# A change to a kernel

A Trainium2 kernel in raw Bass. Each change is traced through the code before it is run; then its result is given, and at the end why.

## The inputs

From the reference program:

~~~python
D_MODEL = 1024
BATCH = 1
SEQ = 256
DEPTH = 2
GRID_W = 64
CTX_LEN = 256
N_MIXERS = 3
MIX_CONV = 0
MIX_ATTN = 1
MIX_MLSTM = 2
NORM_EPS = 1e-6
FFN_HIDDEN = 2816
CONV_WIDTH = 3
ATTN_HEAD_DIM = 128
ATTN_Q_HEADS = D_MODEL // ATTN_HEAD_DIM
ATTN_KV_HEADS = 2
ATTN_GROUP = ATTN_Q_HEADS // ATTN_KV_HEADS
ATTN_Q_DIM = ATTN_Q_HEADS * ATTN_HEAD_DIM
ATTN_KV_DIM = ATTN_KV_HEADS * ATTN_HEAD_DIM
ATTN_QKV_DIM = ATTN_Q_DIM + 2 * ATTN_KV_DIM
Q_BLOCK = 128
ROPE_THETA = 10000.0
MLSTM_HEADS = 4
MLSTM_DV = D_MODEL // MLSTM_HEADS
MLSTM_DK = MLSTM_DV // 2
MLSTM_CHUNK = 64
MLSTM_KD = MLSTM_HEADS * MLSTM_DK
MLSTM_N_GATES = 4 * MLSTM_HEADS
MLSTM_KVG_DIM = MLSTM_KD + D_MODEL + MLSTM_N_GATES
MLSTM_IN_DIM = MLSTM_KVG_DIM + MLSTM_KD + D_MODEL
N_MEM = 256
D_MIX = D_MODEL
SB_HEADS = 8
SB_HEAD_DIM = (D_MIX // 2) // SB_HEADS
SB_WIDTH = SB_HEADS * SB_HEAD_DIM
SB_BLOCK = 128
RET_HEADS = 4
RET_HEAD_DIM = (D_MIX // 2) // RET_HEADS
RET_WIDTH = RET_HEADS * RET_HEAD_DIM
def setup_inputs(seed=0):
    out = dict(first_inputs(seed))
    for name, value in second_inputs(seed + 1).items():
        if name != "x":
            out[name + "_2"] = value
    return out
def setup_inputs(seed=0):
    import zlib
    import numpy as np
    out = dict(_drawn_inputs(seed))
    spreads = {}
    factors = {'attn_q_g': 6.551,
     'attn_k_g': 6.704,
     'mix_norm_2': 3.548,
     'sb_norm_2': 4.801,
     'ret_norm_2': 5.603,
     'xa_norm_2': 8.0,
     'mem_norm_2': 7.642,
     'peer_norm_2': 8.139,
     'final_norm_2': 32.161}
    for name, (base, spread) in spreads.items():
        noise = np.random.default_rng([zlib.crc32(name.encode()), seed]).standard_normal(out[name].shape)
        drawn = base * np.exp(spread * noise) if base else spread * noise
        out[name] = jnp.asarray(drawn.astype(out[name].dtype))
    for name, factor in factors.items():
        out[name] = (out[name] * factor).astype(out[name].dtype)
    return out
~~~

## The kernel

This version passes the check below. Parts that the changes do not touch are left out, as marked.

~~~python
from contextlib import ExitStack, contextmanager
import numpy as np
P = 128
D = 1024
KD = D // P
TOK = 256
F = 2816
KF = F // P
SLOTS = 4
MOD_UNITS = 144
MOD_TILE = [3, 0, 4, 5, 1, 6, 2, 7]
MOD_BY_PE, MOD_BY_DVE = (1, 4, 6), (0, 2, 3, 5, 7)
EARLY = 2 * KD
LATE_PAIRS = (MOD_UNITS - EARLY) // 2
# ... lines 15 to 22 left out
HD = 128
QH, KVH = 8, 2
SBH, SBD = 8, 64
RH = 4
XH = 4
PH, PK, NK = 8, 16, 128
SPAN = 384
CTX, LAT = slice(0, TOK), slice(TOK, 2 * TOK)
# ... lines 31 to 46 left out
LAYER_VECS = 40
# ... lines 48 to 64 left out
    def next(self, k=1):
        self.n += k
        return self.at(self.n)
# ... lines 68 to 84 left out
def two_blocks(nc, io):
# ... lines 86 to 90 left out
    with ctx:
        def sb(name, cols, dt=f32):
# ... lines 93 to 105 left out
        layer_vecs = sb("layer_vecs", LAYER_VECS)
# ... lines 107 to 119 left out
            def take(self, name, cols, dt=f32, **dims):
                start, self.at = self.at, self.at + cols
                assert self.at <= self.end, (name, self.at - self.end)
                tile = nc.alloc_sbuf_tensor_at(name, [P, cols], dt, offset=region + 4 * start)[:, :]
                if dims:
                    (k, n), = dims.items()
                    tile = tile.rearrange(f"p ({k} t) -> p {k} t", **{k: n})
                return tile
# ... lines 128 to 134 left out
        def arena(first=0):
            return Area(arena_at + first, arena_cols - first)
# ... lines 137 to 141 left out
        x1 = area.take("x1", KD * 512, k=KD)
        h1 = area.take("h1", KD * 512, k=KD)
        squares1 = h1
# ... lines 145 to 169 left out
        av = area.take("av", 4 * 256, c=4)
        area.at += AHEAD
        ao_hi = area.take("ao_hi", QH * TOK, f32r, k=QH)
        ao_lo = area.take("ao_lo", QH * TOK, f32r, k=QH)
        area = arena()
        x2 = area.take("x2", KD * TOK, k=KD)
        h2 = area.take("h2", KD * TOK, k=KD)
        squares2 = h2
        squares0 = arena(KD * TOK * 3).take("squares0", KD * TOK, k=KD)
        area.at += AHEAD
        mixed_hi = area.take("mixed_hi", KD * TOK, f32r, k=KD)
        mixed_lo = area.take("mixed_lo", KD * TOK, f32r, k=KD)
# ... lines 182 to 192 left out
        stick = area.take("stick", SBH * SPAN)
        decayed = area.take("decayed", RH * SPAN)
        heads_o = area.take("heads_o", 4 * TOK, c=4)
# ... lines 196 to 202 stand in the diff
        x_k = arena(base).take("x_k", KD * TOK, k=KD)
        x_v = arena(z_at).take("x_v", 2 * D, s=2)
        area = arena(z_at + SBH * SPAN)
        x_q = area.take("x_q", KD * TOK, k=KD)
        area.at += AHEAD
        x_o_hi = area.take("x_o_hi", KD * TOK, f32r, k=KD)
        x_o_lo = area.take("x_o_lo", KD * TOK, f32r, k=KD)
        area = arena(base)
# ... lines 211 to 230 left out
        h2_hi = h2_area.take("h2_hi", KD * TOK, f32r, k=KD)
        h2_lo = h2_area.take("h2_lo", KD * TOK, f32r, k=KD)
# ... lines 233 to 260 left out
        after = P * len(MIX_CONSTS)
# ... lines 262 to 266 left out
        ps = [ps_pairs[n // 2][:, n % 2 * 512:(n % 2 + 1) * 512] for n in range(8)]
# ... lines 268 to 272 left out
        def by_halves(tile):
            return tile.rearrange("p (a t) -> p a t", a=2)
        def unpaired(bank):
# ... lines 276 to 283 stand in the diff
        def gain_col(layer, sub, tile, stream):
            c = ((layer * 3 + sub) * KD + tile) * 2 + stream
            return gain[:, c:c + 1]
# ... lines 287 to 291 left out
        unit_used = sem("unit_used")
        for name in [
# ... lines 294 to 299 left out
            "split",
# ... lines 301 to 326 left out
        S = sems
# ... lines 328 to 331 left out
        def _(sp):
# ... lines 333 to 364 left out
            sp.dma_start(x1[:, :, CTX], io["ctx"]).then_inc(x_loaded, 16)
            sp.dma_start(x1[:, :, LAT], io["x"]).then_inc(x_loaded, 16)
# ... lines 367 to 378 left out
            for n in range(4):
# ... lines 380 to 385 left out
                for half in range(2):
                    begun = SLOTS if n == half == 0 else 0
# ... lines 388 to 390 left out
            for layer in range(LAYERS):
# ... lines 392 to 401 left out
                def acts_load(pair, slot, stored=1):
                    if stored:
                        sp.wait_ge(S[f"spilled{slot}"], spilled[slot].next(16 * stored))
                    sp.dma_start(acts_in[:, 2 * slot:2 * slot + 2, :], acts_dram[pair]).then_inc(S[f"acts_back{slot}"], 16)
# ... lines 406 to 423 left out
            for half, ready in enumerate(("left_ready", "right_ready")):
                sp.wait_ge(S[ready], 2)
# ... lines 426 to 454 left out
        def _(pe):
# ... lines 456 to 458 left out
            def take():
                slot = unit.n % SLOTS
                pe.wait_ge(S["low_ready"], unit.next())
                return [part[:, slot * UNIT:(slot + 1) * UNIT] for part in (high, low)]
# ... lines 463 to 466 left out
            def paired3(out, a, b, start, stop, **more):
                return product3(pairs_of(out), a, [in_pairs(part) for part in b], start, stop, **more)
# ... lines 469 to 488 left out
            def pair(hi, lo):
                return lambda k: (hi[:, k, :], lo[:, k, :])
            def pair_rows(hi, lo):
                return lambda k, s: (hi[:, k, s * P:(s + 1) * P], lo[:, k, s * P:(s + 1) * P])
            def wait(name, k=1):
                pe.wait_ge(S[name], T[name].next(k))
# ... lines 495 to 526 left out
            def project_first(outs, rhs, per_tile=1):
                w = [take() for _ in outs]
                def parts(n, k):
                    return [part[:, k * P:(k + 1) * P] for part in w[n]], [in_pairs(part) for part in rhs[n](k)]
                banks = [pairs_of(out) for out in outs]
                for k in range(KD // 2):
                    wait("normed", per_tile)
# ... lines 534 to 537 left out
                    wait("split")
# ... lines 539 to 541 left out
                T["normed"].next(per_tile * (KD - KD // 2))
                for n in range(len(outs)):
                    for k in range(KD // 2, KD):
                        if n == 0:
                            wait("split")
# ... lines 547 to 566 left out
            def down_tiles(cols):
# ... lines 568 to 571 left out
                rhs = pair(up_hi, up_lo) if t == 512 else pair(up3_hi, up3_lo)
                def tile(o, ready=None):
                    wait("residual_added")
                    for k0, nk in DOWN:
                        project(ps[4 + o % 2][:, 0:t], rhs, nk, k0, HALF, ready)
                for o in range(4):
                    tile(o, None if o else hidden_tile)
# ... lines 579 to 587 stand in the diff
            def project_couple(outs, rhs, ready):
                w = [take() for _ in outs]
                def tiles(n, ks):
                    for k in ks:
                        if n == 0:
                            ready(k)
                        mm = paired3(outs[n], [part[:, k * P:(k + 1) * P] for part in w[n]], rhs(k), k == 0, k == KD - 1)
                    return mm
                for n in range(len(outs)):
                    tiles(n, range(KD - 1))
                for n in range(len(outs)):
                    tiles(n, (KD - 1,)).then_inc(unit_used, 1)
            def to_sbuf(n, rhs, t, fresh=False, rows=0, between=None, ready=None):
# ... lines 601 to 607 left out
                for u in range(4 * fresh, n):
                    if u >= 4:
                        pe.wait_ge(S["evacuated"], T["evacuated"].at(first + u - 3))
                    if not ready or u >= 2:
# ... lines 612 to 620 left out
            def scores(items, q, k, nk, keys):
                def score(n):
                    h, qt = items[n]
                    for j in range(nk):
# ... lines 625 to 631 stand in the diff
                    for kt in range(key_tiles):
                        mm = pe.transpose(ps[2 + n % 2][:, kt * P:(kt + 1) * P], probs[:, n % 2, kt * P:(kt + 1) * P], ident)
                    mm.then_inc(S["flipped"], 1)
                def weigh_values(n):
                    h = items[n][0]
                    wait("flip_copied")
                    if n >= 2:
                        wait("split")
                    for o in range(n_out):
                        for kt in range(key_tiles):
                            mm = pe.matmul(ps[4 + n % 2][:, o * P:(o + 1) * P], v(h, o, kt),
                                           probs_t[:, n % 2, kt * P:(kt + 1) * P], start=(kt == 0),
                                           stop=(kt == key_tiles - 1))
                    mm.then_inc(S["pv_ready"], 1)
                count = len(items)
                for n in range(count + 3):
                    if scored <= n < count:
                        score(n)
                    if n >= 3:
# ... lines 651 to 656 stand in the diff
            for s in range(2):
                for half in range(2):
                    col = s * D + half * 512
                    mm = pe.matmul(ps[2 + 2 * s + half][:, :], ones_row, cond_row[:, col:col + 512], start=True, stop=True)
# ... lines 661 to 758 left out
            project_rows([ps[2 + s][:, 0:KVH * HD] for s in range(4)], pair_rows(h1_hi, h1_lo), KVH * HD, between=last_queries)
            T["evacuated"].next(4)
            wait("head_ready", 2)
            items = [(h, qt) for h in range(QH) for qt in range(2)]
            score = scores(items, lambda h, j, qt: q_heads[:, h, qt * P:(qt + 1) * P], lambda h, j: qk[:, 4 + h // 4, :], 1, 512)
# ... lines 764 to 772 stand in the diff
            def layer_sums():
                wait("gathered")
                pe.wait_ge(S["squared"], T["squared"].value())
# ... lines 776 to 780 left out
            for layer in range(LAYERS):
                def tile_scaled(k):
                    wait("normed")
                    wait("split")
                def between_first(u, first):
                    if u == 1:
                        layer_sums()
                    if u == 2:
                        norm_scale(whole, alone=False)
# ... lines 790 to 799 left out
                def memory_keys(c, bank):
                    project(ps[bank][:, 0:TOK], pair(mem_hi, mem_lo))
# ... lines 802 to 805 left out
                def memory_values(half, banks):
                    project_rows([ps[n][:, :] for n in banks], pair_rows(mem_hi, mem_lo), 512)
                    T["evacuated"].next(2)
                wait("mix_loaded", 16)
                for hd in range(SBH):
                    if hd >= 4:
                        wait("z_copied")
                    part = slice(hd % 2 * SBD, (hd % 2 + 1) * SBD)
                    q, k = sb_q[part, hd // 2, :], sb_k[part, hd // 2, :]
# ... lines 815 to 821 stand in the diff
                wait("z_copied", 4)
                for hd in range(SBH):
                    wait("stick_in")
# ... lines 825 to 895 left out
                out_tiles(pair(mixed_hi, mixed_lo), TOK, gained=True)
                items = [(hd, qt) for hd in range(XH) for qt in range(2)]
                score = scores(items, lambda hd, j, qt: x_q[:, 2 * hd + j, qt * P:(qt + 1) * P],
                               lambda hd, j: x_k[:, 2 * hd + j, :], 2, TOK)
                def between_queries(u, first):
                    if u == 4:
                        norm_sums(squares2, whole, alone=False)
                    if u >= 5:
                        pe.wait_ge(S["evacuated"], T["evacuated"].at(first + u))
# ... lines 905 to 913 stand in the diff
                for u in range(4):
                    for c in query_tiles(u):
                        if c == 15:
                            wait("tile_low", KD)
                        if c >= 4:
                            pe.wait_ge(S["split"], T["split"].at(split + c - 3))
# ... lines 920 to 923 left out
                    if u == 0:
                        norm_sums(squares2, whole, alone=False)
                    pe.wait_ge(S["split"], T["split"].at(split + 4 * u + 4))
# ... lines 927 to 1008 left out
        def _(act):
            T = tallies()
            all_t = list(T.values())
            def wait(name, k=1):
                act.wait_ge(S[name], T[name].next(k))
# ... lines 1014 to 1034 left out
            def residual_squares(x, sq, cols, units, table=True, gained=None):
                if table:
                    act.preload_act_table_set("sqrt_and_others")
                for o in range(KD):
                    first = x is x1 and o == KD - 1
                    used(units - first)
                    T["residual_added"].next()
                    act.wait_ge(S["residual_added"], T["residual_added"].value(2))
                    if gained:
                        hi, gain_at = gained
                        act.activation(hi[:, o, :], x[:, o, :], ACT.Copy, scale=gain_at(o))                            .then_inc(S["normed"], 1)
                    square(x, sq, o, cols, ps[7][:, TOK:2 * TOK] if sq is squares2 else None)
# ... lines 1047 to 1051 left out
            def shift(layer, sub, streams):
                wait("vectors_ready")
                for k in range(KD):
                    for cols, stream in streams:
                        wait("scaled")
# ... lines 1057 to 1066 stand in the diff
            def late_load(slot, pair):
                act.wait_ge(S["late_used"], T["late_used"].value(1))
                act.dma_start(late_raw[:, slot * 2 * UNIT:(slot + 1) * 2 * UNIT], io["mod_late"][pair])\
                    .then_inc(S[f"late_full{slot}"], 16)
            def activate_tiles(n, func, t, late=None, last=False):
                def tile(f, pair):
                    wait("unit_used")
                    wait("product_ready")
                    act.activation(by_halves(act_out[:, f % 2, 0:t]), unpaired(ps[f % 2][:, 0:t]), func).then_inc(S["activated"], 1)
                    if pair is not None:
                        late_load((late + f + 1) % 2, pair + 1)
# ... lines 1078 to 1086 left out
            def to_sbuf(outs, func=ACT.Copy, first=0):
                for u, out in enumerate(outs, first):
                    wait("unit_used")
                    act.activation(by_halves(out), unpaired(ps[u % 4][:, 0:out.shape[-1]]), func).then_inc(S["evacuated"], 1)
                    refill()
            def rows_to_sbuf(outs, units, bank=0):
                used(units)
                for s, out in enumerate(outs):
                    act.activation(out, ps[bank + s][:, 0:out.shape[-1]], ACT.Copy).then_inc(S["evacuated"], 1)
            def softmax_heads(items, scale, keys, out, n_out, ahead=None):
                def flip(n):
                    wait("flipped")
                    act.activation(probs_t[:, n % 2, 0:keys], ps[2 + n % 2][:, 0:keys], ACT.Copy)\
                        .then_inc(S["flip_copied"], 1)
                def result(n):
                    wait("pv_ready")
                    act.activation(out(*items[n]), ps[4 + n % 2][:, 0:n_out * P].rearrange("p (o t) -> p o t", o=n_out),
                                   ACT.Copy).then_inc(S["o_copied"], 1)
                def exponentials(n):
                    wait("max_ready")
                    act.activation(probs[:, n % 2, 0:keys], score_bank(n)[:, 0:keys], ACT.Exp,
                                   bias=stats[:, 2 + n % 2:3 + n % 2], scale=scale(n),
                                   accum_out=stats[:, 4 + n % 2:5 + n % 2]).then_inc(S["exp_ready"], 1)
                count = len(items)
                if ahead:
                    exponentials(0)
                    ahead()
                for n in range(count + 3):
                    if n >= 3:
                        result(n - 3)
                    if 2 <= n < count + 2:
                        flip(n - 2)
                    if n < count and not (ahead and n == 0):
                        exponentials(n)
# ... lines 1121 to 1130 left out
            act.activation(sum_row, ps[7][0:1, :], ACT.Copy).then_inc(S["row_kept"], 1)
# ... lines 1132 to 1137 left out
            two, one = [(CTX, 1), (LAT, 0)], [(LAT, 0)]
# ... lines 1139 to 1161 left out
            def heads_to_sbuf(parts, first):
                for u, (out, squared) in enumerate(parts):
# ... lines 1164 to 1166 left out
                    act.activation(by_halves(squared), bank, ACT.Square).then_inc(S["evacuated"], 1)
# ... lines 1168 to 1180 left out
            for s in range(4):
                act.activation(av[:, s, :], ps[2 + s][:, 0:KVH * HD], ACT.Copy).then_inc(S["evacuated"], 1)
            T["evacuated"].next(14)
            softmax_heads([(h, qt) for h in range(QH) for qt in range(2)], lambda n: head_inverse[:, 8 + n:9 + n], 512,
                          lambda h, qt: ao_hi[:, h:h + 1, qt * P:(qt + 1) * P], 1)
            residual_squares(x1, squares1, LAT, 1)
            act.wait_ge(loaded, 32)
            ffn(1, 2, LAT, one, (None, None), x2, squares0, (h2_hi, lambda k: vecs2[:, k:k + 1]))
            whole = slice(0, TOK)
            for layer in range(LAYERS):
                used(2)
                roots(whole)
                act.dma_start(mem_raw, io["mem"]).then_inc(S["mem_loaded"], 16)
                act.dma_start(tables_m, io["tables_m"]).then_inc(S["mix_loaded"], 16)
                used(6)
                wait("mem_loaded", 16)
                squares(mem_raw, mem_squares, whole, ps[7][:, TOK:2 * TOK])
# ... lines 1198 to 1204 stand in the diff
                    used(1)
                    wait("evacuated")
                    act.activation(r_g[:, c, :], r_g[:, c, :], ACT.Silu).then_inc(S["gate_ready"], 1)
                act.preload_act_table_set("natural_log_exp_and_others")
                for hd in range(SBH):
                    wait("z_ready")
                    act.activation(z[:, hd * SPAN:(hd + 1) * SPAN], ps[hd % 4][:, 0:SPAN], ACT.Copy, scale=SBD ** -0.5)\
                        .then_inc(S["z_copied"], 1)
                for half in range(2):
                    wait("z_copied", 4)
                    part = slice(half * 4 * SPAN, (half + 1) * 4 * SPAN)
                    act.activation(soft[:, part], z[:, part], ACT.Abs).then_inc(S["act_step"], 1)
                    wait("act_step")
                    act.activation(soft[:, part], soft[:, part], ACT.Exp, scale=-1.0).then_inc(S["act_step"], 1)
                    wait("act_step")
                    act.activation(soft[:, part], soft[:, part], ACT.Ln, bias=1.0).then_inc(S["soft_ready"], 1)
                def memory_keys(c, bank):
                    wait("unit_used")
                    act.activation(by_halves(x_k[:, c, :]), unpaired(ps[bank][:, 0:TOK]), ACT.Copy).then_inc(S["evacuated"], 1)
# ... lines 1224 to 1231 left out
                for hd in range(SBH):
                    wait("stick_arg")
                    part = stick[:, hd * SPAN:(hd + 1) * SPAN]
                    act.activation(part, part, ACT.Relu, scale=-1.0).then_inc(S["act_step"], 1)
                    wait("act_step")
                    act.activation(part, part, ACT.Exp, scale=-1.0).then_inc(S["stick_exp"], 1)
# ... lines 1238 to 1267 left out
                residual_squares(x2, squares2, whole, 1, table=False, gained=(h2_hi, layer_gain(16)))
                to_sbuf([x_q[:, c, :] for c in range(5)])
                roots(whole)
# ... lines 1271 to 1273 left out
                def last_queries():
                    wait("unit_used")
                    act.activation(by_halves(x_q[:, KD - 1, :]), unpaired(ps[(KD - 1) % 4][:, 0:TOK]), ACT.Copy)\
                        .then_inc(S["evacuated"], 1)
                    refill()
                softmax_heads([(hd, qt) for hd in range(XH) for qt in range(2)], lambda n: query_scale[:, n % 2:n % 2 + 1], TOK,
                              lambda hd, qt: x_o_hi[:, 2 * hd:2 * hd + 2, qt * P:(qt + 1) * P], 2, last_queries)
                residual_squares(x2, squares2, whole, 1, gained=(mixed_hi, layer_gain(32)))
# ... lines 1282 to 1288 stand in the diff
                        wait("unit_used")
                        act.activation(by_halves(p_q_hi[:, c, :]), unpaired(ps[c % 4][:, 0:TOK]), ACT.Copy)\
                            .then_inc(S["evacuated"], 1)
# ... lines 1292 to 1295 left out
                    if u == 0:
                        roots(whole)
                        wait("key_scale")
                    wait("unit_used")
                    for s in range(2):
                        act.activation(scores[:, s, 4 * u:4 * u + 4, :],
                                       ps[key_bank(u) + s][:, :].rearrange("p (c k) -> p c k", c=4), ACT.Copy,
# ... lines 1303 to 1314 left out
                def spill(j, pair):
                    act.wait_ge(S["gelu_done"], T["gelu_done"].value())
                    act.dma_start(acts_dram[pair], acts_out[:, j % 4 - 1:j % 4 + 1, :]).then_inc(S[f"spilled{j // 2 % 2}"], 16)
# ... lines 1318 to 1333 left out
                for a, out in ((2, gates_of), (0, picked[:, 1, :]), (1, picked[:, 0, :])):
                    wait("choice_flipped")
                    act.activation(out, ps[4 + a][:, 0:TOK], ACT.Copy).then_inc(S["picked_ready"], 1)
                def keep_spread(g, first):
                    wait("spread")
                    sums = ps_pairs[1 + g % 2][:, :].rearrange("p (q n a) -> p a n q", q=SPREAD, a=2)
                    act.activation(weight_of[:, :, bass.ds(first, SPREAD)], sums[:, 0], ACT.Copy).then_inc(S["spread_kept"], 1)
# ... lines 1341 to 1353 left out
                act.dma_start(x2, x2_dram).then_inc(S["x2_back"], 16)
# ... lines 1355 to 1366 left out
                act.activation(y_rows[:, 1, 0:512], ps[6][:, :], ACT.Copy).then_inc(S["rows_copied"], 1)
                refill()
                for b in range(4):
                    T["residual_added"].next()
                    act.wait_ge(S["residual_added"], T["residual_added"].value(2))
                    for k in (2 * b, 2 * b + 1):
                        act.activation(h2_hi[:, k, :], x2[:, k, :], ACT.Copy,
                                       scale=vecs2[:, LAYER_VECS + k:LAYER_VECS + k + 1])\
                            .then_inc(S["normed"], 1)
# ... lines 1376 to 1395 left out
        def _(dve):
            T = tallies()
            all_t = list(T.values())
            def wait(name, k=1):
                dve.wait_ge(S[name], T[name].next(k))
# ... lines 1401 to 1410 left out
            def norm(x, h, cols, gains, done, split=None, inverted=False, last_low=False, kept_low=False):
# ... lines 1412 to 1416 left out
                for k in range(KD):
                    if last_low and k == 1:
                        low_parts(1)
                    for c, g in gains(k):
                        dve.scalar_tensor_tensor(out=h[:, k, c], in0=x[:, k, c], scalar=g,
                                                 in1=ps[7][:, c.start - cols.start:c.stop - cols.start],
                                                 op0=ALU.mult, op1=ALU.mult).then_inc(S[done], 1)
# ... lines 1424 to 1427 left out
            def gather(sq, k, cols, part=None):
                wait("squared")
                if 1 <= k < KD - 1:
                    settle()
                    old = sq[:, 0, cols] if part is None else part
# ... lines 1433 to 1437 left out
            def lower(lo, whole, hi):
                return dve.tensor_tensor(lo, whole, hi.bitcast(f32), ALU.subtract)
            def low_parts(units):
                for _ in range(units):
# ... lines 1442 to 1444 left out
                    lower(low[:, col], raw[:, col], high[:, col]).then_inc(S["low_ready"], 1)
            def product_tiles(n, t, split=True, late=None):
# ... lines 1447 to 1451 left out
                def products(f, j):
                    wait("unit_used", 2)
                    wait("activated")
                    a, b = by_halves(act_out[:, f % 2, 0:t]), unpaired(ps[2 + f % 2][:, 0:t])
                    if not split:
                        dve.tensor_tensor(by_halves(conv_in[:, j, :]), a, b, ALU.mult).then_inc(S["product_ready"], 1)
                        return
                    hi, lo = (up_hi, up_lo) if t == 512 else (up3_hi, up3_lo)
                    mark(dve.tensor_tensor(by_halves(hi[:, j, :]), a, b, ALU.mult))
                    mark(dve.tensor_tensor(by_halves(product[:, f % 2, 0:t]), a, b, ALU.mult))
                    settle()
                    lower(lo[:, j, :], product[:, f % 2, 0:t], hi[:, j, :]).then_inc(S["product_ready"], 1)
                is_late = late is not None
                with repeat(dve, n // 4, all_t, {"unit_used": 8, "activated": 4, "dve_step": 8 * split + 4 * is_late,
                                                 "high_ready": 8, "late_full0": 32 * is_late, "late_full1": 32 * is_late,
                                                 "late_used": 16 * is_late}) as i:
                    for f in range(4):
# ... lines 1469 to 1482 stand in the diff
            def add_down(layer, sub, streams):
                with repeat(dve, KD // 4, all_t, {"unit_used": 8, "high_ready": 8}) as i:
                    for o in range(4):
                        wait("unit_used", 2)
                        add_tile(o % 2, i * 4 + o, layer, sub, streams)
                        low_parts(2)
            def add_down_late(layer, sub, streams):
                pair = LATE_PAIRS - 1
                for o in range(KD):
                    wait("unit_used", 2)
                    add_tile(o % 2, o, layer, sub, streams)
                    low_parts(2)
                    if o == 0:
                        late_begin(pair % 2)
                    if 1 <= o <= 4:
                        late_sum(pair % 2, (o - 1) // 2, (o - 1) % 2)
                    if o == 5:
                        late_end(pair)
            def lower_gained(k, x, parts, scale):
# ... lines 1502 to 1513 stand in the diff
                        dve.wait_ge(S["residual_added"], T["residual_added"].value(o + 3))
                        lower_gained(o, x[:, o, :], gained, vecs2[:, o:o + 1])
                    if not gained or o == KD - 1:
                        low_parts(units - (then is not None and o == KD - 1))
                    gather(sq, o, cols if x is x1 else slice(0, TOK))
# ... lines 1519 to 1528 left out
            def late_end(pair):
                dve.wait_ge(S["late_used"], T["late_used"].value(1))
                c = pair * 4 + 2 * EARLY
                mark(dve.tensor_tensor(mod[:, bass.ds(c, 4)], mod_sums[:, 0, 0:4], vecs[:, bass.ds(c + V_MODB, 4)], ALU.add))
                settle()
            def late_sums(slot, pair):
                late_begin(slot)
                for u in range(2):
# ... lines 1537 to 1546 stand in the diff
                    wait("normed")
                    dve.scalar_tensor_tensor(out=by_halves(parts[1][:, o, :]), in0=total,
                                             scalar=layer_vecs[:, first + o:first + o + 1],
                                             in1=by_halves(parts[0][:, o, :].bitcast(f32)), op0=ALU.mult, op1=ALU.subtract)\
                        .then_inc(S["split"], 1)
                    if o:
                        gather(squares2, o - 1, whole, ps[7][:, TOK:2 * TOK])
                gather(squares2, KD - 1, whole)
                own_residual(KD)
            def softmax_heads(count, scale, keys, parts, n_out):
                def top_of(n):
                    wait("score_ready")
                    mark(dve.tensor_reduce(stats[:, n % 2:n % 2 + 1], score_bank(n)[:, 0:keys], AX.X, ALU.max, negate=True))
                    settle()
                    dve.tensor_scalar(stats[:, 2 + n % 2:3 + n % 2], stats[:, n % 2:n % 2 + 1], scale(n), None, ALU.mult)\
                        .then_inc(S["max_ready"], 1)
                def lower_result(n):
                    wait("o_copied")
                    hi, lo = parts(n)
                    lower(lo, ps[4 + n % 2][:, 0:n_out * P].rearrange("p (o t) -> p o t", o=n_out), hi)\
                        .then_inc(S["split"], 1)
                def normalise(n):
                    wait("exp_ready")
                    mark(dve.reciprocal(stats[:, 6 + n % 2:7 + n % 2], stats[:, 4 + n % 2:5 + n % 2]))
                    settle()
                    dve.tensor_scalar(probs[:, n % 2, 0:keys], probs[:, n % 2, 0:keys], stats[:, 6 + n % 2:7 + n % 2],
                                      None, ALU.mult).then_inc(S["prob_ready"], 1)
                for n in range(count + 3):
                    if n < count:
                        top_of(n)
                    if 1 <= n <= count:
                        normalise(n - 1)
                    if n >= 3:
                        lower_result(n - 3)
# ... lines 1581 to 1589 left out
            for half in range(2):
                c = 16 * half
                units = list(enumerate(MOD_BY_DVE))
# ... lines 1593 to 1630 left out
            two, one = [(CTX, 1), (LAT, 0)], [(LAT, 0)]
            def modulated(layer, sub, cols, streams, **first):
                def split(k):
                    for c, stream in streams:
                        wait("normed")
                        hi, lo = (h1_hi[:, k, c], h1_lo[:, k, c]) if len(streams) == 2 else (h3_hi[:, k, :], h3_lo[:, k, :])
                        ins = dve.scalar_tensor_tensor(out=lo, in0=h1[:, k, c], scalar=mod_col(layer, sub, 0, k, stream),
                                                       in1=hi.bitcast(f32), op0=ALU.add, op1=ALU.subtract)
                    ins.then_inc(S["split"], 1)
# ... lines 1640 to 1681 left out
            for k in range(KD):
# ... lines 1683 to 1686 left out
                lower(up_lo[:, k, :], conv_in[:, k, :], up_hi[:, k, :]).then_inc(S["conv_done"], 1)
# ... lines 1688 to 1701 left out
            def turn_queries(c, bank):
                part, tmp = q_heads[:, 2 * c:2 * c + 2, :], with_sin[:, c % 2]
# ... lines 1704 to 1708 left out
                dve.tensor_tensor(part, part, tmp, ALU.add).then_inc(S["head_ready"], 1)
            def turn_keys(bank):
                part, tmp = qk[:, 4:6, LAT], qk_squares[:, 4, :].rearrange("p (g t) -> p g t", g=2)
# ... lines 1712 to 1715 left out
                dve.tensor_tensor(part, part, tmp, ALU.add).then_inc(S["head_ready"], 1)
# ... lines 1717 to 1737 left out
            mark(dve.tensor_scalar(head_inverse[:, 8:24], head_inverse[:, 8:24], HD ** -0.5, None, ALU.mult))
            settle()
            low_parts(1)
            T["unit_used"].next(12)
            softmax_heads(16, lambda n: head_inverse[:, 8 + n:9 + n], 512, lambda n: [part[:, n // 2:n // 2 + 1, n % 2 * P:(n % 2 + 1) * P]
# ... lines 1743 to 1749 stand in the diff
            whole = slice(0, TOK)
            def plain(x, parts, first, h=h2):
                def split(k):
                    wait("normed")
                    lower(parts[1][:, k, :], h[:, k, :], parts[0][:, k, :]).then_inc(S["split"], 1)
                T["scaled"].next(KD)
                norm(x, h, whole, lambda k: [(whole, layer_vecs[:, first + k:first + k + 1])], "scaled", split)
            for layer in range(LAYERS):
                mark(dve.tensor_copy(layer_vecs[:, :], vecs2[:, layer * LAYER_VECS:(layer + 1) * LAYER_VECS]))
# ... lines 1759 to 1789 left out
                for k in range(KD):
                    gather(mem_squares, k, whole, ps[7][:, TOK:2 * TOK])
# ... lines 1792 to 1800 left out
                for c in range(4, 8):
                    turned_tile(c)
                wait("scale_ready")
# ... lines 1804 to 1816 stand in the diff
                T["squared"].next(2)
                T["unit_used"].next(16)
                wait("z_copied", SBH)
# ... lines 1820 to 1823 left out
                for half in range(2):
                    wait("soft_ready")
                    part = slice(half * 4 * SPAN, (half + 1) * 4 * SPAN)
                    mark(dve.scalar_tensor_tensor(out=soft[:, part], in0=stick[:, part], scalar=-1.0, in1=soft[:, part],
# ... lines 1828 to 1875 left out
                for rounded in (True, False):
                    for c in range(4):
                        mark(dve.tensor_tensor(mixed_hi[:, 4 + c, :] if rounded else in_bank(ret_banks, c),
                                               in_bank(ret_banks, c), r_g[:, c, :], ALU.mult))
                settle()
                for c in range(4):
                    ins = lower(mixed_lo[:, 4 + c, :], in_bank(ret_banks, c), mixed_hi[:, 4 + c, :])
                ins.then_inc(S["mixed_ready"], 1)
                add_gained((h2_hi, h2_lo), 16)
                wait("rooted")
                mark(dve.reciprocal(query_scale, roots_of[:, 0:2]))
                settle()
                mark(dve.tensor_scalar(query_scale, query_scale, 256 ** -0.5, None, ALU.mult))
                settle()
# ... lines 1890 to 1896 stand in the diff
                T["evacuated"].next(24)
                def split_query(c):
                    dve.wait_ge(S["evacuated"], T["evacuated"].at(evacuated + tile_out(c)))
                    lower(by_halves(p_q_lo[:, c, :]), unpaired(ps[c % 4][:, 0:TOK]), by_halves(p_q_hi[:, c, :]))\
# ... lines 1901 to 1907 stand in the diff
                        for c in (between or {}).get(next(step), ()):
                            split_query(c)
                        settle()
# ... lines 1911 to 1936 left out
                for c in range(4, 8):
                    split_query(c)
                    if c > 4:
                        tile_low(2 * c - 10)
# ... lines 1941 to 1947 stand in the diff
                tile_low(7)
                T["tile_low"].next(2)
                T["scaled"].next(KD)
# ... lines 1951 to 1960 left out
                halves_p, half_i = [part.rearrange("p (g a k) -> p g a k", a=2, k=PK) for part in (top_p, top_f)]
# ... lines 1962 to 1988 left out
                total = stats[:, 16:32]
# ... lines 1990 to 2032 left out
                def weigh(m, j):
# ... lines 2034 to 2039 left out
                    lower(weighed_lo[:, b, :], weighed[:, b, :], weighed_hi[:, b, :]).then_inc(S["weighted"], 1)
# ... lines 2041 to 2070 left out
                for b in range(4):
                    wait("rows_flipped")
                    dve.tensor_tensor(x2[:, 2 * b:2 * b + 2, :], ps[b][:, :].rearrange("p (k t) -> p k t", k=2),
                                      x2[:, 2 * b:2 * b + 2, :], ALU.add).then_inc(S["residual_added"], 1)
# ... lines 2075 to 2117 left out
def constant_columns():
    i = np.arange(P)
    one = {
# ... lines 2121 to 2239 left out
~~~

## The check

Each version is built for the chip and then run in the instruction-level simulator with its race detector on. The run must end, and the outputs must be finite and agree with the reference within bounds. A version can fail by a data race, a semaphore race, a deadlock, NaN or inf, wrong values, a read of memory that it has not written, or a refusal by the build. The simulator fills memory that was never written with NaN and refuses most reads of bytes that still belong to an earlier tile.

## Change 1, to the kernel above

~~~diff
--- before.py
+++ after.py
@@ -196,7 +196,6 @@
         turned = area.take("turned", 4 * 512)
         tables_m = area.take("tables_m", MIX_COLS)
         mem_raw = arena(KD * TOK * 2).take("mem_raw", KD * TOK, k=KD)
-        mem = arena(KD * TOK * 3).take("mem", KD * TOK, k=KD)
         mem_squares = turned.rearrange("p (k t) -> p k t", k=KD)
         mem_hi = Area(acts_at, ACTS).take("mem_hi", KD * TOK, f32r, k=KD)
         mem_lo = Area(0, HOT).take("mem_lo", KD * TOK, f32r, k=KD)
@@ -276,8 +275,12 @@
             return bank.rearrange("p (t a) -> p a t", a=2)
         def key_bank(u):
             return 6 if u == 3 else 4
+        def scaled_tile_of(k):
+            return ps[6 + k % 2][:, k % 2 * TOK:(k % 2 + 1) * TOK]
         def score_bank(n):
             return ps[(0, 1, 6)[n % 3]]
+        def first_out(count):
+            return score_bank(count - 3), score_bank(count - 2)
         def mod_col(layer, sub, kind, tile, stream, n=1):
             c = ((layer * 9 + sub * 3 + kind) * KD + tile) * 2 + stream
             return mod[:, c:c + n]
@@ -579,9 +582,24 @@
                 with repeat(pe, KD // 4 - 1, all_t, {"unit_used": 8, "residual_added": 4}):
                     for o in range(4):
                         tile(o)
-            def out_tiles(rhs, n, ready=None, gained=False):
+            def first_tiles(rhs, banks):
+                w, done = {}, {0: 0, 1: 0}
+                def part(o, n=KD):
+                    if o not in w:
+                        w[o] = take()
+                    tiles = range(done[o], min(done[o] + n, KD))
+                    done[o] = tiles.stop
+                    for k in tiles:
+                        mm = paired3(banks[o][:, 0:TOK], [part[:, k * P:(k + 1) * P] for part in w[o]], rhs(k), k == 0,
+                                     k == KD - 1)
+                    return mm
+                return part
+            def out_tiles(rhs, n, ready=None, gained=False, begun=None):
                 for o in range(KD):
                     wait("residual_added")
+                    if begun and o < 2:
+                        begun(o).then_inc(unit_used, 1)
+                        continue
                     if gained and o >= 2:
                         pe.wait_ge(S["split"], T["split"].value(o - 1))
                     project(ps[4 + o % 2][:, 0:n], rhs, ready=None if o else ready)
@@ -625,7 +643,7 @@
                         mm = pe.matmul(score_bank(n)[:, 0:keys], q(h, j, qt), k(h, j), start=(j == 0), stop=(j == nk - 1))
                     mm.then_inc(S["score_ready"], 1)
                 return score
-            def softmax_heads(items, score, scored, v, n_out, keys):
+            def softmax_heads(items, score, scored, v, n_out, keys, begun, begin):
                 key_tiles = keys // P
                 def flip(n):
                     wait("prob_ready")
@@ -651,6 +669,8 @@
                         weigh_values(n - 3)
                     if 2 <= n < count + 2:
                         flip(n - 2)
+                    for o, tiles in begin.get(n - count, ()):
+                        begun(o, tiles)
                 wait("split", 2)
             wait("ones_ready")
             pe.wait_ge(cond_loaded, 32)
@@ -764,9 +784,11 @@
             for n in range(2):
                 score(n)
             pe.wait_ge(S["evacuated"], T["evacuated"].value())
+            begun = first_tiles(pair(ao_hi, ao_lo), first_out(len(items)))
             softmax_heads(items, score, 2,
-                          lambda h, o, kt: av[:, kt, h // 4 * HD:(h // 4 + 1) * HD], 1, 512)
-            out_tiles(pair(ao_hi, ao_lo), TOK)
+                          lambda h, o, kt: av[:, kt, h // 4 * HD:(h // 4 + 1) * HD], 1, 512,
+                          begun, {-1: [(0, 3)], 0: [(0, 3)], 1: [(1, 3)], 2: [(1, 3)]})
+            out_tiles(pair(ao_hi, ao_lo), TOK, begun=begun)
             ffn(LAT)
             whole = slice(0, TOK)
             T["squared"].next(KD)
@@ -815,7 +837,7 @@
                     pe.matmul(ps[hd % 4][:, 0:TOK], k[:, 0:P], q, start=True, stop=True)
                     pe.matmul(ps[hd % 4][:, TOK:SPAN], k[:, P:TOK], q[:, P:TOK], start=True, stop=True)\
                         .then_inc(S["z_ready"], 1)
-                wait("split", KD)
+                wait("tile_low", KD)
                 T["normed"].next(KD)
                 for c in range(3):
                     memory_keys(c, 4 + c)
@@ -905,9 +927,11 @@
                         score(u - 5)
                 to_sbuf(8, h, TOK, between=between_queries, ready=tile_scaled)
                 pe.wait_ge(S["evacuated"], T["evacuated"].value())
+                begun = first_tiles(pair(x_o_hi, x_o_lo), first_out(len(items)))
                 softmax_heads(items, score, 3,
-                              lambda hd, o, kt: x_v[:, kt, (2 * hd + o) * P:(2 * hd + o + 1) * P], 2, TOK)
-                out_tiles(pair(x_o_hi, x_o_lo), TOK, gained=True)
+                              lambda hd, o, kt: x_v[:, kt, (2 * hd + o) * P:(2 * hd + o + 1) * P], 2, TOK,
+                              begun, {-1: [(0, 2)], 0: [(0, 2)], 1: [(1, 2)], 2: [(1, 2), (0, 2)]})
+                out_tiles(pair(x_o_hi, x_o_lo), TOK, gained=True, begun=begun)
                 scaled_x = pair(mixed_hi, mixed_lo)
                 pe.wait_ge(S["evacuated"], T["evacuated"].value())
                 evacuated, split = T["evacuated"].n, T["split"].n + KD
@@ -1057,10 +1081,10 @@
                         out = h1_hi[:, k, cols] if len(streams) == 2 else h3_hi[:, k, :]
                         act.activation(out, h1[:, k, cols], ACT.Identity,
                                        bias=mod_col(layer, sub, 0, k, stream)).then_inc(S["normed"], 1)
-            def high_of(hi, whole=h2):
+            def high_of(hi, whole):
                 for k in range(KD):
                     wait("scaled")
-                    act.activation(hi[:, k, :], whole[:, k, :], ACT.Copy).then_inc(S["normed"], 1)
+                    act.activation(hi[:, k, :], whole(k), ACT.Copy).then_inc(S["normed"], 1)
             def down_units(n):
                 with repeat(act, n // 8, all_t, {"unit_used": 8}):
                     used(8)
@@ -1198,7 +1222,7 @@
                 used(4)
                 roots(whole)
                 used(8)
-                high_of(mem_hi, mem)
+                high_of(mem_hi, scaled_tile_of)
                 used(4)
                 T["evacuated"].next(20)
                 for c in range(4):
@@ -1282,7 +1306,7 @@
                 act.dma_start(x2_dram, x2).then_inc(S["x2_stored"], 16)
                 def tile_high(k):
                     wait("scaled")
-                    act.activation(h2_hi[:, k, :], ps[6 + k % 2][:, k % 2 * TOK:(k % 2 + 1) * TOK], ACT.Copy)\
+                    act.activation(h2_hi[:, k, :], scaled_tile_of(k), ACT.Copy)\
                         .then_inc(S["tile_high"], 1)
                 for u in range(4):
                     for c in query_tiles(u):
@@ -1469,14 +1493,14 @@
                         tile(f, i * 4 + f)
                 for f in range(n % 4):
                     tile(f, n // 4 * 4 + f)
-            def add_tile(o, j, layer, sub, streams, x=x1):
+            def add_tile(o, j, layer, sub, streams, x=x1, banks=ps[4:6]):
                 for n, (c, stream) in enumerate(streams):
                     col = ((layer * 9 + sub * 3 + 2) * KD) * 2 + stream
                     out, old = x1[:, j, c] if x is x1 else x[:, j, :], x1[:, j, c]
                     if len(streams) == 2:
                         bank = unpaired(ps[4 + o][:, :])[:, n, :]
                     else:
-                        bank, out, old = unpaired(ps[4 + o][:, 0:TOK]), by_halves(out), by_halves(old)
+                        bank, out, old = unpaired(banks[o][:, 0:TOK]), by_halves(out), by_halves(old)
                     ins = dve.scalar_tensor_tensor(out=out, in0=bank, scalar=mod[:, bass.ds(j * 2 + col, 1)], in1=old,
                                                    op0=ALU.mult, op1=ALU.add)
                 ins.then_inc(S["residual_added"], 1)
@@ -1502,12 +1526,12 @@
                 wait("normed")
                 dve.scalar_tensor_tensor(out=parts[1][:, k, :], in0=x, scalar=scale, in1=parts[0][:, k, :].bitcast(f32),
                                          op0=ALU.mult, op1=ALU.subtract).then_inc(S["split"], 1)
-            def add_last(layer, sub, cols, streams, units, x=x1, sq=squares1, gained=None, then=None):
+            def add_last(layer, sub, cols, streams, units, x=x1, sq=squares1, gained=None, then=None, first=ps[4:6]):
                 for o in range(KD):
                     if then and o == KD - 1:
                         make_gain(*then)
                     wait("unit_used", units)
-                    add_tile(o % 2, o, layer, sub, streams, x)
+                    add_tile(o % 2, o, layer, sub, streams, x, first if o < 2 else ps[4:6])
                     if gained and o < KD - 1:
                         low_parts(units)
                     if gained:
@@ -1537,10 +1561,10 @@
                     for stream in range(2):
                         late_sum(slot, u, stream)
                 late_end(pair)
-            def add_gained(parts, first):
+            def add_gained(parts, first, begun=ps[4:6]):
                 for o in range(KD):
                     wait("unit_used")
-                    total = unpaired(ps[4 + o % 2][:, 0:TOK])
+                    total = unpaired((begun if o < 2 else ps[4:6])[o % 2][:, 0:TOK])
                     mark(dve.tensor_tensor(total, total, by_halves(x2[:, o, :]), ALU.add))
                     settle()
                     dve.tensor_copy(by_halves(x2[:, o, :]), total).then_inc(S["residual_added"], 1)
@@ -1743,7 +1767,7 @@
                                                           for part in (ao_hi, ao_lo)], 1)
             T["evacuated"].next(14)
             T["head_summed"].next(2)
-            add_last(1, 1, LAT, one, 1, then=(1, 2))
+            add_last(1, 1, LAT, one, 1, then=(1, 2), first=first_out(16))
             own_residual(KD)
             ffn(1, 2, LAT, one, (None, None), x2, squares0, (h2_hi, h2_lo), kept_low=True)
             assert T["high_ready"].n == UNITS_1 + SLOTS
@@ -1804,13 +1828,14 @@
                 T["scaled"].next(KD)
                 def mem_low(k):
                     wait("normed")
-                    lower(mem_lo[:, k, :], mem[:, k, :], mem_hi[:, k, :]).then_inc(S["split"], 1)
-                for k in range(KD):
-                    dve.scalar_tensor_tensor(out=mem[:, k, :], in0=mem_raw[:, k, :], scalar=layer_vecs[:, 24 + k:25 + k],
-                                             in1=ps[7][:, 0:TOK], op0=ALU.mult, op1=ALU.mult).then_inc(S["scaled"], 1)
-                    if k:
-                        mem_low(k - 1)
-                mem_low(KD - 1)
+                    lower(mem_lo[:, k, :], scaled_tile_of(k), mem_hi[:, k, :]).then_inc(S["tile_low"], 1)
+                for pair in range(0, KD, 2):
+                    for k in (pair, pair + 1):
+                        dve.scalar_tensor_tensor(out=scaled_tile_of(k), in0=mem_raw[:, k, :], scalar=layer_vecs[:, 24 + k:25 + k],
+                                                 in1=ps[7][:, 0:TOK], op0=ALU.mult, op1=ALU.mult).then_inc(S["scaled"], 1)
+                    for k in (pair, pair + 1):
+                        mem_low(k)
+                    wait("tile_low", 2)
                 scaled_rows([r_v[:, s, :] for s in range(2)], 4)
                 for c in range(4):
                     scaled_tile(r_g[:, c, :], c)
@@ -1890,7 +1915,7 @@
                 T["unit_used"].next(8)
                 softmax_heads(8, lambda n: query_scale[:, n % 2:n % 2 + 1], TOK, lambda n: [part[:, n // 2 * 2:n // 2 * 2 + 2, n % 2 * P:(n % 2 + 1) * P]
                                                               for part in (x_o_hi, x_o_lo)], 2)
-                add_gained((mixed_hi, mixed_lo), 32)
+                add_gained((mixed_hi, mixed_lo), 32, first_out(8))
                 T["evacuated"].next(24 + 20)
                 T["unit_used"].next(20)
                 evacuated = T["evacuated"].n
@@ -1901,7 +1926,7 @@
                         .then_inc(S["split"], 1)
                 def tile_low(k):
                     wait("tile_high")
-                    lower(h2_lo[:, k, :], ps[6 + k % 2][:, k % 2 * TOK:(k % 2 + 1) * TOK], h2_hi[:, k, :]).then_inc(S["tile_low"], 1)
+                    lower(h2_lo[:, k, :], scaled_tile_of(k), h2_hi[:, k, :]).then_inc(S["tile_low"], 1)
                 def best_16(values, src, where, groups, between=None):
                     step = iter(range(5))
                     def end():
@@ -1941,7 +1966,7 @@
                         tile_low(2 * c - 9)
                         wait("tile_low", 2)
                     for k in range(2 * c - 8, 2 * c - 6):
-                        dve.scalar_tensor_tensor(out=ps[6 + k % 2][:, k % 2 * TOK:(k % 2 + 1) * TOK], in0=x2[:, k, :],
+                        dve.scalar_tensor_tensor(out=scaled_tile_of(k), in0=x2[:, k, :],
                                                  scalar=layer_vecs[:, 32 + k:33 + k], in1=ps[7][:, 0:TOK],
                                                  op0=ALU.mult, op1=ALU.mult).then_inc(S["scaled"], 1)
                 tile_low(6)
~~~

### Trace

1. Hunks in order.
- 196: the SBUF tile `mem` is dropped.
- 276: new `scaled_tile_of(k)`, which is `ps[6][:, 0:256]` for even k and `ps[7][:, 256:512]` for odd k; new `first_out(count)`, a pair of score banks.
- 579: new `first_tiles`; `out_tiles` takes `begun`.
- 625, 651: the PE `softmax_heads` issues `begun(o, tiles)` late in its loop.
- 764, 905: schedules for 16 and 8 items.
- 815: the PE wait for the memory becomes `tile_low` by 8 instead of `split` by 8.
- 1057, 1198: `high_of` reads `whole(k)`, now PSUM.
- 1282, 1901, 1941: the same expressions under the new name.
- 1469, 1502, 1537, 1743, 1890: DVE reads output tiles 0 and 1 from `first_out`.
- 1804: the memory scaling runs in pairs through PSUM and increments `tile_low`.

2. Which banks? `score_bank(n)` is `ps[(0, 1, 6)[n % 3]]`. For 16 items, 13 % 3 = 1 gives bank 1 and 14 % 3 = 2 gives bank 6; item 15 keeps bank 0. For 8 items, 5 % 3 = 2 gives bank 6 and 6 % 3 = 0 gives bank 0; item 7 keeps bank 1. PE and DVE call the function with the same counts, `len(items)` against 16 and 8, so writer and reader agree.

3. Are those banks free when PE begins? In the 16-item loop at n = 15, PE issues score(15) to bank 0, weigh_values(12), flip(13), then `begun(0, 3)` into bank 1. Flip(13) waits the 14th `prob_ready`, which DVE raises after `exp_ready` 14, so DVE's maximum and ACT's exponential have both finished reading bank 1. At n = 17 tile 1 goes to bank 6; flip(14) ran at n = 16. With 8 items, flip(5) at n = 7 frees bank 6 and flip(6) at n = 8 frees bank 0 before n = 9. No later score goes to either bank. Transposes use 2 and 3 and the value products use 4 and 5, so no other engine touches a begun bank.

4. Are the operands ready? `weigh_values(m)` waits one `split` from m = 2, so after weigh_values(m) items 0 to m−2 have their low parts, and `lower_result` itself waited `o_copied` for the high parts.
- 16 items, tile k needs items 2k and 2k+1. At n = 15, weigh(12) proves items 0..10; tiles 0..2 need 0..5. At n = 16, weigh(13) proves 0..11; tiles 3..5 need up to 11, exactly covered. At n = 17 and 18, tile 1 takes inputs 0..2 and 3..5, covered already.
- 8 items, inputs 2h and 2h+1 need items 2h and 2h+1. At n = 7, weigh(4) proves 0..2; inputs 0, 1 need items 0, 1. At n = 8, weigh(5) proves 0..3; inputs 2, 3 need 2, 3. At n = 10, weigh(7) proves 0..5; inputs 4, 5 need 4, 5.

The margin is zero at n = 16, 8 and 10 but holds. The closing `wait("split", 2)` covers the remaining inputs before `out_tiles`.

5. Does `first_tiles` cover each k once? Attention: tile 0 does 0..2, 3..5, then 6..7 by `begun(0)`; tile 1 likewise. Cross: tile 0 does 0..1, 2..3, 4..5, then 6..7; tile 1 does 0..1, 2..3, then 4..7. `start` is true at k = 0 and `stop` at k = 7. The groups lie in distinct banks, so one start does not clear another's written-bits. `mm` is bound at each call because no range is empty. The comprehension variable `part` does not rebind the function's name.

6. Can `take()` stall PE inside the softmax for ever? Unit one is taken at n = count−1 and unit two at n = count+1, before either `unit_used` increment. DVE does no `low_parts` in that loop, so two units must already be ready. DVE calls `low_parts(1)` just before the 16-item loop, and `assert T["high_ready"].n == UNITS_1 + SLOTS` shows a stream kept four units ahead of use. In the cross case ACT's `last_queries` runs `refill()` before its remaining loop. The low-part producer there is left out, but with four slots two ahead is within the scheme. The slots stay held until `begun(o).then_inc(unit_used, 1)`, issued in order 0, 1, so no early overwrite appears.

7. Does DVE read complete sums? `add_last` and `add_gained` wait `unit_used` before each tile; the increment hangs on the last matmul of that tile. `add_tile` with `one` takes the single-stream branch that uses `banks[o]`. The operands keep one PSUM tensor and one SBUF tensor, so the Trainium skill's limit of one PSUM tensor input for VectorE is kept.

8. Are the borrowed banks reused too soon? Cross: query tile c = 0 writes `ps[0]`, which held output tile 1. Output tile 7 waits `split` value 6, meaning tiles 0..5 have had their last DVE read, so bank 0 is released earlier on PE's own queue. Bank 6 is next written by PE in `norm_sums`, which first waits `gathered`, raised by DVE after its reads of output tile 0. Attention: `ffn` writes banks 0 to 3 only from normed inputs, which need all residual adds. Tiles 2 and 3 enter banks 4 and 5 after the full `split` count for the value products.

9. Memory through PSUM, first pair. DVE writes k = 0 to bank 6 reading `ps[7][:, 0:TOK]`, then k = 1 into bank 7's other half, raising `scaled` 1 and 2. ACT reads bank 6 while DVE is in bank 7: distinct banks. `mem_low(0)` waits `normed` 1 and reads bank 6 while ACT reads bank 7. `mem_low(1)` waits `normed` 2, so ACT has left bank 7. Then `wait("tile_low", 2)` orders DVE's reads before its rewrites. Middle pair 2, 3 begins with ACT idle, so reading bank 7 for the scale meets nobody. The last pair 6, 7 ends with `tile_low` at 8. Had DVE run one ahead as before, ACT in bank 7 could have met a scale read; the pairing removes that. Each scaling has PSUM output fp32 and one PSUM tensor input, which is legal.

10. Does bank 6 or 7 belong to PE at that time? `memory_keys(2, 6)` writes bank 6 only after `wait("tile_low", KD)`. `scaled_rows(..., 4)` has two outputs, suggesting banks 4 and 5, and z scores use 0 to 3. The high half of bank 7 last held the memory squares sum, consumed before `scale_ready`. The PE lines between are partly left out, and nothing printed puts another writer there.

11. Counters: DVE adds 8 and waits 4 × 2 of `tile_low`; PE waits 8 here and 8 later at c == 15. DVE's later increments are balanced by its waits and `next(2)`. `split` loses 8 on DVE and 8 on PE together. ACT's `normed` and `scaled` are unchanged.

12. Names: `mem` has no printed reader left. `high_of` lost its default; the only printed call passes two arguments. A call in left-out lines cannot be judged.

13. Weighing: no printed fault was found. The riskiest access is tile 0's early read of inputs at the zero-margin trips, closed by `if n >= 2: wait("split")`, with the bank release closed by `wait("prob_ready")` in `flip`. The remaining doubt is left-out users of bank 6 and the weight lead in step 6. The forecast is a pass.

Verdict before the run: it passes the check (chance of passing: 86 in 100).

### Result

The version passed the check. It also gave the right result on a Trainium2 chip.

## Why change 1 passed

A near version failed with a data race:

~~~text
PsumBankConflict: PSUM bank conflict (core 0): DVE READ(bank3) and the earlier Activation READ(bank3) both use PSUM bank 7, partitions 0-31, and nothing orders them: the earlier instruction is Activation instruction #790 and engine DVE is only synchronized with Activation instructions through #789.
Prior Instruction I-19596 : ACT Activation wait:S[scaled]>=90 out=[dt.float32r@mem_hi_96_set+256:[[2048, 128], [1, 256]]] in=[dt.float32@bank3_set+768:[[1024, 128], [1, 256]], 0, 1, 0] func=ActivationFunctionType.Copy  update:S[normed]++1
[cut]
~~~

From that version to this one:

~~~diff
--- before.py
+++ after.py
@@ -1830,13 +1830,11 @@
                     wait("normed")
                     lower(mem_lo[:, k, :], scaled_tile_of(k), mem_hi[:, k, :]).then_inc(S["tile_low"], 1)
-                for k in range(KD):
-                    if k >= 2:
-                        wait("tile_low")
-                    dve.scalar_tensor_tensor(out=scaled_tile_of(k), in0=mem_raw[:, k, :], scalar=layer_vecs[:, 24 + k:25 + k],
-                                             in1=ps[7][:, 0:TOK], op0=ALU.mult, op1=ALU.mult).then_inc(S["scaled"], 1)
-                    if k:
-                        mem_low(k - 1)
-                mem_low(KD - 1)
-                T["tile_low"].next(2)
+                for pair in range(0, KD, 2):
+                    for k in (pair, pair + 1):
+                        dve.scalar_tensor_tensor(out=scaled_tile_of(k), in0=mem_raw[:, k, :], scalar=layer_vecs[:, 24 + k:25 + k],
+                                                 in1=ps[7][:, 0:TOK], op0=ALU.mult, op1=ALU.mult).then_inc(S["scaled"], 1)
+                    for k in (pair, pair + 1):
+                        mem_low(k)
+                    wait("tile_low", 2)
                 scaled_rows([r_v[:, s, :] for s in range(2)], 4)
                 for c in range(4):
~~~

The delicate place is the memory scaling, moved from the SBUF tile `mem` into PSUM. `scaled_tile_of(k)` puts odd tiles in `ps[7][:, 256:512]`, while every scaling also reads `in1=ps[7][:, 0:TOK]`. The halves are disjoint, but the Trainium skill's PSUM page counts two engines in one bank and quadrant as a collision, reads against reads included. The message applies the same rule.

In the near version DVE scaled tile 2 after `mem_low(0)` and one `tile_low`, which prove only ACT's copy of tile 0. The message shows that state: ACT #790 reads `bank3_set+768` into `mem_hi_96_set+256`, which is tile 1 in bank 7, and DVE is synchronized only through #789. The DVE instruction is not printed; the scaling of tile 2 is the likely one, since `mem_low(1)` waits `normed` first.

Here `for k in (pair, pair + 1): mem_low(k)` makes DVE wait for both copies before the next pair's scaling reads bank 7. Inside a pair ACT copies the even tile from bank 6, and the odd copy cannot start before the odd scaling raises `scaled`. `wait("tile_low", 2)` then orders DVE's own reads before it rewrites the two tiles. In the kernel before the change ACT read `mem` in SBUF, so this conflict could not arise.

The trace in hindsight. The forecast was right. Step 9 decided it: it followed the first, middle and last pairs and said that running one ahead could let ACT in bank 7 meet a scale read, which the near version's message shows. Step 13 ranked tile 0's early input read as riskiest; its margin does hold, as recounted in step 4. Step 6 rested on a left-out low-part producer, and step 10 on left-out lines and a guess at the banks of `scaled_rows`; the simulator pass settles those doubts for the check, and the chip run gave the right result.

To carry over. When an intermediate moves from SBUF into the free half of a PSUM bank that another engine keeps reading, order the engines by bank rather than by columns, and check each read of the old half against the other engine's latest copy from the new half.
